# A change to a kernel

A Trainium2 kernel in raw Bass. Each change is traced through the code before it is run; then its result is given, and at the end why.

## The inputs

From the reference program:

~~~python
D_MODEL = 1024
BATCH = 1
SEQ = 256
DEPTH = 2
GRID_W = 64
ROPE_THETA = 10000.0
BLK = 128
N_BRANCH = 4
HEAD_DIM = 64
BRANCH_W = 512
LN_EPS = 1e-5
NEG_INF = -1e30
SWA_HEADS = 8
SWA_KV_HEADS = 2
SWA_WINDOW = 128
MLA_HEADS = 8
MLA_Q_RANK = 384
MLA_KV_RANK = 256
MLA_NOPE = 64
MLA_ROPE = 32
MLA_V = 64
DIFF_HEADS = 4
DIFF_QK = 64
DIFF_V = 128
NAT_HEADS = 8
NAT_KR_MAX = 8
NAT_KC = 16
PEER_HEADS = 8
PEER_NKEYS = 128
PEER_EXPERTS = PEER_NKEYS * PEER_NKEYS
PEER_DKEY = 256
PEER_TOPK = 16
PEER_TOK_BLK = 128
DN_ALPHA = (2 * DEPTH) ** 0.25
DN_BETA = (8 * DEPTH) ** -0.25
IN_WIDTHS = (
    SWA_HEADS * HEAD_DIM, SWA_KV_HEADS * HEAD_DIM, SWA_KV_HEADS * HEAD_DIM,
    MLA_Q_RANK, MLA_KV_RANK, MLA_ROPE,
    DIFF_HEADS * 2 * DIFF_QK, DIFF_HEADS * 2 * DIFF_QK, DIFF_HEADS * DIFF_V,
    NAT_HEADS * HEAD_DIM, NAT_HEADS * HEAD_DIM, NAT_HEADS * HEAD_DIM,
)
IN_SPLITS = tuple(int(v) for v in np.cumsum(IN_WIDTHS)[:-1])
D_IN = int(sum(IN_WIDTHS))
D_FF = 2816
def setup_inputs(seed=0):
    out = dict(first_inputs(seed))
    for name, value in second_inputs(seed + 1).items():
        if name != "x":
            out[name + "_2"] = value
    return out
def setup_inputs(seed=0):
    import zlib
    import numpy as np
    out = dict(_drawn_inputs(seed))
    spreads = {}
    factors = {'ada_b': 4.914,
     'swa_sink': 8.0,
     'mla_q_norm': 8.0,
     'mla_q_up': 7.953,
     'mla_kv_norm': 8.0,
     'mla_kv_up': 3.57,
     'diff_lambda_q1': 8.0,
     'diff_lambda_k1': 8.0,
     'diff_lambda_q2': 8.0,
     'diff_lambda_k2': 8.0,
     'diff_subln': 8.0,
     'nat_rpb': 8.0,
     'w_gate': 2.84,
     'ada_b_2': 3.763,
     'norm_mix_2': 8.0,
     'norm_ffn_2': 6.911,
     'gdn_norm_2': 8.0,
     'pool_scale_2': 2.851,
     'att_q_norm_2': 8.0,
     'att_k_norm_2': 8.0,
     'ffn_conv_b_2': 24.926}
    for name, (base, spread) in spreads.items():
        noise = np.random.default_rng([zlib.crc32(name.encode()), seed]).standard_normal(out[name].shape)
        drawn = base * np.exp(spread * noise) if base else spread * noise
        out[name] = jnp.asarray(drawn.astype(out[name].dtype))
    for name, factor in factors.items():
        out[name] = (out[name] * factor).astype(out[name].dtype)
    return out
~~~

## The kernel

This version passes the check below. Parts that the changes do not touch are left out, as marked.

~~~python
import itertools
import math
from contextlib import ExitStack, contextmanager
import concourse.bass as bass
from concourse import mybir
F32 = mybir.dt.float32
U32 = mybir.dt.uint32
FR = mybir.dt.float32r
ACT = mybir.ActivationFunctionType
ALU = mybir.AluOpType
AX = mybir.AxisListType
REDUCE = bass.bass_isa.ReduceOp
P = 128
D = 1024
T = 256
TB = T // P
KD = D // P
DEPTH = 2
NEG = -1e30
LN_EPS = 1e-5
RMS_EPS = 1e-6
# ... lines 22 to 31 left out
class Chain:
    def __init__(self, engine, sem, base=0):
        self.engine, self.sem, self.base, self.n = engine, sem, base, 0
# ... lines 35 to 38 left out
class Stage:
    def __init__(self, nc, name, stack):
        self.nc, self.name, self.stack, self.sems = nc, name, stack, []
    def sb(self, name, shape, dt=F32):
        return self.stack.enter_context(self.nc.sbuf_tensor(f"{self.name}_{name}", shape, dt))
    def ps(self, name, shape, dt=F32):
        return self.stack.enter_context(self.nc.psum_tensor(f"{self.name}_{name}", shape, dt))
    def sem(self, name):
        s = self.stack.enter_context(self.nc.semaphore(f"{self.name}_{name}"))
        self.sems.append(s)
        return s
@contextmanager
def stage(nc, name):
    with ExitStack() as stack:
        s = Stage(nc, name, stack)
        yield s
        for sem in s.sems:
            nc.gpsimd.sem_clear(sem)
        nc.all_engine_barrier()
def row_of(dram_row):
    return dram_row.partition_broadcast(P)
def rows_first(w):
    return w.rearrange("(k p) n -> p k n", p=P)
class Ahead:
    def __init__(self, nc, stack, name, shapes, slots, sources=None, tiles=None, side="left"):
        self.sources = sources
        def tile(n, shape):
            return stack.enter_context(nc.sbuf_tensor(f"{name}_{n}", shape, F32, side=side))
        self.tiles = tiles or [[tile(f"w{j}_{u}", shape) for j, shape in enumerate(shapes)] for u in range(slots)]
        self.loaded = [stack.enter_context(nc.semaphore(f"{name}_loaded{u}")) for u in range(slots)]
        self.slots, self.adds = slots, 16 * len(shapes)
# ... lines 70 to 72 left out
    def load(self, sync, n, slot, sources):
        for tile, src in zip(self.tiles[slot], sources(n)):
            sync.dma_start(tile[:], src).then_inc(self.loaded[slot], 16)
class Room:
    def __init__(self, memory):
        self.memory, self.at = memory, 0
    def tile(self, *sizes):
        n = math.prod(sizes)
        flat = self.memory[:, self.at:self.at + n]
        self.at += n
        names = "abcd"[:len(sizes)]
        return flat.rearrange(f"p ({' '.join(names)}) -> p {' '.join(names)}", **dict(zip(names, sizes))) if len(sizes) > 1 else flat
class Parts:
    def __init__(self, nc, stack, name, shape):
        self.hi = stack.enter_context(nc.sbuf_tensor(f"{name}_hi", shape, FR))
        self.lo = stack.enter_context(nc.sbuf_tensor(f"{name}_lo", shape, FR))
    def write_hi(self, act, at, value):
        return act.activation(self.hi[at], value, ACT.Copy)
    def write_lo(self, dve, at, value):
        return dve.tensor_tensor(self.lo[at], value, self.hi[at].bitcast(F32), ALU.subtract)
class SharedParts(Parts):
    def __init__(self, hi, lo):
        self.hi, self.lo = hi, lo
# ... lines 96 to 99 left out
class Pieces:
    K = 4
    def __init__(self, s, pre, name, NW):
        self.pre = pre
        s.sems += pre.loaded
        self.parts = [Parts(s.nc, s.stack, f"{s.name}_{name}{v}", [P, self.K, NW]) for v in range(2)]
        self.hi_done, self.split, self.used = s.sem(name + "_hi_done"), s.sem(name + "_split"), s.sem(name + "_used")
    def load(self, sync, q, slot):
        sync.wait_ge(self.split, q - (self.pre.slots - 1))
        self.pre.load(sync, q, slot, self.pre.sources)
    def hi(self, act, q, slot, v, loads):
        act.wait_ge(self.pre.loaded[slot], loads * 16)
        act.wait_ge(self.used, q + 1)
        self.parts[v].write_hi(act, slice(None), self.pre.tiles[slot][0][:]).then_inc(self.hi_done, 1)
    def lo(self, dve, q, slot, v, loads):
# ... lines 115 to 227 stand in the diff
        self.silu, self.ada_w, self.ada_b, self.mods = silu, ada_w, ada_b, mods
        self.w = room.tile(2, 2, self.CW)
        self.bias = room.tile(self.CW)
        self.acc = room.tile(self.CW)
        self.total = self.w[:, 0, 0]
        self.w_in = [s.sem("mod_w_in0"), s.sem("mod_w_in1")]
        self.ready, self.added, self.summed = s.sem("mod_ready"), s.sem("mod_added"), s.sem("mod_summed")
        self.bias_in, self.stored = s.sem("mod_bias_in"), s.sem("mod_stored")
        self.begun = s.sem("mod_begun")
    def begin_vector(self, dve):
        dve.memset(self.bias[:], 0.0).then_inc(self.ready, 1)
        dve.sem_inc(self.added, 1)
    def begin_pool(self, pool):
        pool.sem_inc(self.summed, 1)
    def begin_act(self, act):
        act.sem_inc(self.stored, 16)
    def load(self, sync, unit, m, col, q):
        at = bass.ds(col, self.CW)
        if q == 0:
            sync.wait_ge(self.ready, 1)
            sync.wait_ge(self.added, unit * KD + 1)
            sync.wait_ge(self.stored, unit * 16 + 16)
            sync.dma_start(self.bias[0:1], self.ada_b[m].unsqueeze(0)[:, at]).then_inc(self.bias_in, 16)
# ... lines 251 to 271 left out
MIX_COLS, FFN_COLS = 0, 3 * D
MIX_GATE, FFN_GATE = 2 * D, 5 * D
def stay_awake(pe, out, left, right, times):
    for _ in range(times):
        pe.matmul(out, left, right, start=True, stop=True)
class TurnedNorm:
    def __init__(self, s, g, x, row, gain_cols, uP, uT, u, banks):
        self.g, self.x, self.row, self.gain_cols, self.rms = g, x, row, gain_cols, gain_cols is not None
        self.uP, self.uT, self.u = uP, uT, u
        self.ps = banks.rearrange("p b h (k t) -> p b (h k) t", k=KD // 2)
        self.st = s.sb("norm_st", [P, TB, 2, 6])
        self.mv = s.sb("norm_mv", [P, TB, 2])
        self.sd = s.sb("norm_sd", [P, TB, 1])
        self.rstd = s.sb("norm_rstd", [P, TB, 1])
        self.minus = s.sb("norm_minus", [P, 1])
        self.gain = s.sb("norm_gain", [P, KD])
        self.scale = s.sb("norm_scale", [P, KD])
        self.rows = s.sb("norm_rows", [2 * KD, P])
        self.cols = s.sb("norm_cols", [P, 2 * KD])
        self.row_in, self.gain_in, self.row_turned, self.cols_done = (s.sem("norm_row_in"), s.sem("norm_gain_in"),
                                                                      s.sem("norm_row_turned"), s.sem("norm_cols_done"))
        self.stats_done, self.root_done, self.rstd_done = s.sem("norm_stats_done"), s.sem("norm_root_done"), s.sem("norm_rstd_done")
        self.u_done = [s.sem(f"norm_u_done{b}") for b in range(TB)]
        self.turned, self.uT_vector, self.uT_act, self.hi_done = (s.sem("norm_turned"), s.sem("norm_uT_vector"),
                                                                  s.sem("norm_uT_act"), s.sem("norm_hi_done"))
    def load(self, sync):
        sync.dma_start(self.rows[:], self.row.rearrange("(k p) -> k p", p=P)).then_inc(self.row_in, 16)
        if self.rms:
            sync.dma_start(self.gain[:], self.gain_cols).then_inc(self.gain_in, 16)
# ... lines 301 to 308 stand in the diff
                mm = pe.transpose(self.ps[:, b, k], self.u[:, b, k * P:(k + 1) * P], self.g.ident[:])
            mm.then_inc(self.turned, 1)
    def columns(self, dve, link):
        dve.wait_ge(self.row_turned, 1)
        link(dve.tensor_copy(self.cols[:], self.ps[:, 0, 0, 0:2 * KD]))
        link(dve.tensor_scalar_add(self.scale[:], self.cols[:, KD:2 * KD], 1.0))
        if self.rms:
            dve.wait_ge(self.gain_in, 16)
            link(dve.tensor_tensor(self.scale[:], self.scale[:], self.gain[:], ALU.mult))
        dve.sem_inc(self.cols_done, 1)
    def stats(self, dve, link, b):
        x, sd = self.x, self.sd[:, b]
        if self.rms:
            dve.tensor_tensor_reduce(out=self.u[:, b], in0=x[:, b], in1=x[:, b], scale=1.0 / D, scalar=RMS_EPS,
                                     op0=ALU.mult, op1=ALU.add, accum_out=sd).then_inc(self.stats_done, 1)
        else:
# ... lines 325 to 327 left out
            dve.tensor_scalar_add(sd, self.mv[:, b, 1:2], LN_EPS).then_inc(self.stats_done, 1)
    def root(self, act, b):
        act.wait_ge(self.stats_done, b + 1)
        act.activation(self.sd[:, b], self.sd[:, b], ACT.Sqrt).then_inc(self.root_done, 1)
    def first_factors(self, dve, link):
# ... lines 333 to 338 left out
    def first_rows(self, act):
        act.wait_ge(self.rstd_done, 1)
        act.activation(self.u[:, 0], self.x[:, 0], ACT.Identity, bias=0.0 if self.rms else self.minus[:],
                       scale=self.rstd[:, 0]).then_inc(self.u_done[0], 1)
    def second_rows(self, dve, link):
        dve.wait_ge(self.root_done, 2)
        link(dve.reciprocal(self.rstd[:, 1], self.sd[:, 1]))
        for h in range(2):
# ... lines 347 to 352 left out
            ins.then_inc(self.u_done[1], 1)
    def half_on_vector(self, dve, b):
        dve.wait_ge(self.turned, 2 * b + 1)
        for k in range(0, 4):
            ins = dve.tensor_scalar(self.uT[:, k, b * P:(b + 1) * P], self.ps[:, b, k], self.scale[:, k:k + 1], self.cols[:, k:k + 1],
                                    ALU.mult, ALU.add)
        ins.then_inc(self.uT_vector, 1)
    def half_on_act(self, act, b):
        act.wait_ge(self.turned, 2 * b + 2)
        act.wait_ge(self.cols_done, 1)
        for k in range(4, KD):
            ins = act.activation(self.uT[:, k, b * P:(b + 1) * P], self.ps[:, b, k], ACT.Identity, bias=self.cols[:, k:k + 1],
                                 scale=self.scale[:, k:k + 1])
        ins.then_inc(self.uT_act, 1)
    def high(self, act, b):
        for h, done in enumerate((self.uT_vector, self.uT_act)):
            act.wait_ge(done, b + 1)
            at = (slice(None), slice(h * 4, h * 4 + 4), slice(b * P, (b + 1) * P))
            self.uP.write_hi(act, at, self.uT[at]).then_inc(self.hi_done, 1)
    def low(self, dve, b):
        for h in range(2):
# ... lines 374 to 471 stand in the diff
        pe.wait_ge(ready, b + 1)
        for c0 in range(0, chunks, 4):
            for c in range(c0, min(c0 + 4, chunks)):
                mm = pe.transpose(ps[:, bank, (c - c0) * P:(c - c0 + 1) * P], src[:, b, c * P:(c + 1) * P], ident[:])
            mm.then_inc(turned, 1)
            bank += 1
def turn_out(act, ps, dst, chunk0, chunks, turned, done=None, first=0):
    bank = first
    for b in range(TB):
        for c0 in range(0, chunks, 4):
            n = min(4, chunks - c0)
            act.wait_ge(turned, bank - first + 1)
# ... lines 484 to 488 left out
def weight_pieces(w, NW):
    cols = rows_first(w)
# ... lines 491 to 500 left out
def project_and_prepare(nc, name, g, xP, pre, proj, scratch, qsw, q_gain, kv_gain, q_up, kv_up, mq, mkv, kcat, rope64, rope32):
    NW, HALVES, CHUNKS = IN_W, 2, len(IN_ORDER)
# ... lines 503 to 506 left out
    with stage(nc, name) as s:
        pieces = Pieces(s, pre, "piece", NW)
        gain = s.sb("gain", [P, Q_RANK + KV_RANK])
# ... lines 510 to 514 left out
        sd = s.sb("sd", [P, TB, 2])
        rstd = s.sb("rstd", [P, TB, 2])
        ps = s.ps("ps", [P, 2, TB, 512])
# ... lines 518 to 521 left out
        gain_in, tab_in = s.sem("gain_in"), s.sem("tab_in")
        link_v, sums_done, root_done = s.sem("link_v"), s.sem("sums_done"), s.sem("root_done")
        cn_done, turned, cnT_done = s.sem("cn_done"), s.sem("turned"), s.sem("cnT_done")
# ... lines 525 to 688 left out
    STEPS = [(k, h) for k in KINDS for h in (range(0, 8, 2) if k == "mla" else range(4))]
# ... lines 690 to 750 left out
        mask_in, bias_in, row_in = s.sem("mask_in"), s.sem("bias_in"), s.sem("row_in")
        link_v, link_d, lam_sum, lam_exp, bias_done = (s.sem("link_v"), s.sem("link_d"), s.sem("lam_sum"),
                                                       s.sem("lam_exp"), s.sem("bias_done"))
        turned, qkT_done, qk_done = s.sem("turned"), s.sem("qkT_done"), s.sem("qk_done")
# ... lines 755 to 1037 left out
    CW, QUARTERS = 512, 4
    def __init__(self, s, units, silu, ada_w, ada_b, row_out, first):
        self.units, self.silu, self.first, self.row_out = units, silu, first, row_out
        self.cols, self.bias_row = rows_first(ada_w), ada_b.unsqueeze(0)
        self.w = s.sb("mod_w", [P, self.QUARTERS, 2, self.CW])
        self.bias = s.sb("mod_bias", [P, 2, self.CW])
        self.acc = s.sb("mod_acc", [P, 2, self.CW])
        self.total = s.sb("mod_total", [P, 2, self.CW])
        self.w_in = [s.sem(f"mod_w_in{q}") for q in range(self.QUARTERS)]
        self.bias_in = [s.sem(f"mod_bias_in{v}") for v in range(2)]
        self.ready, self.added, self.summed = s.sem("mod_ready"), s.sem("mod_added"), s.sem("mod_summed")
        self.begun = s.sem("mod_begun")
        self.stored = [s.sem(f"mod_stored{v}") for v in range(2)]
    def at(self, n):
        return slice(self.first + n * self.CW, self.first + (n + 1) * self.CW)
    def begin_vector(self, dve):
        dve.memset(self.bias[:], 0.0).then_inc(self.ready, 1)
# ... lines 1055 to 1063 left out
        acc = self.acc[:, n % 2]
# ... lines 1065 to 1084 left out
    def end_sync(self, sync):
        for v in range(2):
            sync.wait_ge(self.stored[v], 16 * ((self.units + 1 - v) // 2))
# ... lines 1088 to 1090 left out
    HK = Pieces.K // 2
    STEPS = D // NW * NB
    with stage(nc, name) as s:
        pieces = Pieces(s, pre, "piece", NW)
        work = MergeModulation(s, *mod)
        sig = s.sb("sig", [P, 2, TB, NW])
        part = s.sb("part", [P, TB, NW])
        ps_g = s.ps("ps_g", [P, 2, TB, NW])
        ps_b = s.ps("ps_b", [P, 2, TB, NW])
        sig_done, added, link_v = s.sem("sig_done"), s.sem("added"), s.sem("link_v")
# ... lines 1101 to 1137 left out
            def _(pool):
                for n in range(work.units):
                    work.sum(pool, n)
# ... lines 1141 to 1191 left out
    def __init__(self, s, x, y, gate_row, g_row, b_row, room=None):
        self.x, self.y, self.rows = x, y, (g_row, b_row)
        self.gate_row, self.gate_in = gate_row, s.sem("gate_in")
        room = room or Room(s.sb("rows", [P, (3 + TB) * D])[:])
        self.gate, self.g, self.b, self.r = room.tile(D), room.tile(D), room.tile(D), room.tile(TB, D)
        self.st = s.sb("st", [P, TB, 2, 6])
        self.mv = s.sb("mv", [P, TB, 2])
        self.sd = s.sb("sd", [P, TB, 1])
        self.rows_in, self.stats_done, self.root_done = s.sem("rows_in"), s.sem("stats_done"), s.sem("root_done")
    def load(self, sync):
        sync.dma_start(self.gate[:], row_of(self.gate_row)).then_inc(self.gate_in, 16)
        sync.dma_start(self.g[:], row_of(self.rows[0])).then_inc(self.rows_in, 16)
        sync.dma_start(self.b[:], row_of(self.rows[1])).then_inc(self.rows_in, 16)
    def root(self, act, b):
        act.wait_ge(self.stats_done, b + 1)
        act.activation(self.sd[:, b], self.sd[:, b], ACT.Sqrt).then_inc(self.root_done, 1)
    def weigh(self, dve, link, b, h):
        at = slice(h * 512, (h + 1) * 512)
# ... lines 1210 to 1212 left out
        link(dve.scalar_tensor_tensor(out=r, in0=self.x[:, b, at], scalar=DN_ALPHA, in1=r, op0=ALU.mult, op1=ALU.add))
# ... lines 1214 to 1219 left out
        link(dve.scalar_tensor_tensor(out=self.r[:, b], in0=self.r[:, b], scalar=self.mv[:, b, 0:1], in1=self.g[:],
                                      op0=ALU.subtract, op1=ALU.mult))
# ... lines 1222 to 1224 left out
        link(dve.scalar_tensor_tensor(out=self.x[:, b], in0=self.r[:, b], scalar=self.sd[:, b], in1=self.b[:],
                                      op0=ALU.mult, op1=ALU.add))
class GatedSum:
    def __init__(self, s, x, y, gate_row):
        self.x, self.y, self.gate_row = x, y, gate_row
        self.t = s.sb("t", [P, TB, D])
        self.gate = s.sb("gate", [P, D])
        self.gate_in = s.sem("gate_in")
    def load(self, sync):
        sync.dma_start(self.gate[:], row_of(self.gate_row)).then_inc(self.gate_in, 16)
    def weigh(self, dve, link, b, h):
        at = slice(h * 512, (h + 1) * 512)
# ... lines 1237 to 1243 left out
def turn_project_norm(nc, name, g, src, pre, x, gate_row, ln_rows, row, gain_cols, uP, uT, ahead, room=None, spare=None):
# ... lines 1245 to 1253 left out
        parts = [parts_of(q) for q in range(NQ)]
        hi_done, split = s.sem("hi_done"), s.sem("split")
# ... lines 1256 to 1259 left out
        norm = TurnedNorm(s, g, x, row, gain_cols, uP, uT, res.r if ln_rows else res.t, ps_t[:])
        turned, src_hi, src_done = s.sem("turned"), s.sem("src_hi"), s.sem("src_done")
        link_v, y_done = s.sem("link_v"), s.sem("y_done")
        with nc.Block() as block:
            @block.sync
            def _(sync):
                res.load(sync)
                norm.load(sync)
                for first in ahead:
                    first(sync)
# ... lines 1270 to 1366 left out
    WIDE, NARROW = 4, 4
# ... lines 1368 to 1393 left out
        row = s.sb("row", [P, 2, GRP, NKEYS])
        col = s.sb("col", [P, 2, GRP, NKEYS])
# ... lines 1396 to 1399 left out
        ps = s.ps("ps", [P, TB, 512])
# ... lines 1401 to 1405 left out
        link_v, shifted, exp_done, slots_done, turned = (s.sem("link_v"), s.sem("shifted"), s.sem("exp_done"),
                                                         s.sem("slots_done"), s.sem("turned"))
# ... lines 1408 to 1620 left out
    HK = KD // 2
    with stage(nc, name) as s:
        pre = Ahead(nc, s.stack, name, [[P, KD, P]], RING, sources, [[kept[:, j * IN_RING // RING:(j + 1) * IN_RING // RING].rearrange("p n t -> p (n t)").rearrange("p (k c) -> p k c", k=KD)] for j in range(RING)])
# ... lines 1624 to 1638 left out
        work = SpreadModulation(s, Room(kept[:, IN_RING:].rearrange("p n t -> p (n t)")), silu, *ada, mods)
# ... lines 1640 to 1644 left out
        assert sum(count for _, _, count in spread) == ROUNDS and TILES == ROUNDS * ROUND and RING == 2 and EARLY % RING == 0
# ... lines 1646 to 1717 left out
            def _(pool):
                def step(h, u, loads, unit, m, col):
                    if m is not None and u == 4:
                        work.sum(pool, unit)
                work.begin_pool(pool)
                rounds(pool, step)
# ... lines 1724 to 1813 left out
            uT = s.sb("uT", [P, KD, T])
        res = Residual(s, x, y, gate_row, *ln_rows)
        ps = s.ps("ps", [P, TB, 2, 4 * P])
        norm = TurnedNorm(s, g, x, row, gain_cols, uP, uT, res.r, ps[:])
        link_v = s.sem("link_v")
        with nc.Block() as block:
            @block.sync
            def _(sync):
                res.load(sync)
                norm.load(sync)
                for first in ahead:
                    first(sync)
            @block.tensor
            def _(pe):
                norm.turn_rows(pe)
                for b in range(TB):
                    norm.turn(pe, b)
                stay_awake(pe, y[:, 0, 0:T], g.ident[:], x[:, 0, 0:T], 7)
# ... lines 1832 to 1867 left out
    def __init__(self, nc, stack, name, wanted):
        self.tile = {n: stack.enter_context(nc.sbuf_tensor(f"{name}_{n}", shape, F32)) for n, (shape, src) in wanted.items()}
        self.sources = {n: src for n, (shape, src) in wanted.items()}
        self.loaded, self.all = stack.enter_context(nc.semaphore(f"{name}_loaded")), 16 * len(wanted)
# ... lines 1872 to 1886 left out
        ones = s.sb("ones", [P, P])
# ... lines 1888 to 1903 left out
        link_v, link_a, sq_done, n_done, root_done = s.sem("link_v"), s.sem("link_a"), s.sem("sq_done"), s.sem("n_done"), s.sem("root_done")
# ... lines 1905 to 2144 left out
            def _(sync):
                for first in ahead:
                    first(sync)
# ... lines 2148 to 2375 left out
            def _(sync):
                for q in range(pre.slots, CHUNKS * HALVES):
                    sync.wait_ge(pieces.split, q - (pre.slots - 1))
                    pre.load(sync, divmod(q, HALVES), q % pre.slots, pre.sources)
# ... lines 2380 to 2487 left out
            def _(pool):
                pool.wait_ge(in_, 32)
                for h in range(ATT_H):
                    if h >= 2:
                        pool.wait_ge(stt_done, h - 1)
                    pool.tensor_scalar(bias[:, h % 2], bias0[:], slope[:, h:h + 1], 1.0, ALU.mult, ALU.mult).then_inc(bias_done, 1)
# ... lines 2494 to 2599 left out
def conv_ffn(nc, name, g, hP, pre, pre_d, taps_d, bias_d, x, gate_row, following=None):
# ... lines 2601 to 2605 left out
    with stage(nc, name) as s:
# ... lines 2607 to 2646 left out
        with nc.Block() as block:
# ... lines 2648 to 2651 left out
                def load(n, slot):
                    sync.wait_ge(up_split, n * 2 + (2 - 2 * RING))
                    pre.load(sync, n, slot, pre.sources)
                    sync.wait_ge(down_split, n * 2 + (2 - 2 * RING))
                    pre_d.load(sync, n, slot, pre_d.sources)
# ... lines 2657 to 2695 left out
            def _(act):
# ... lines 2697 to 2701 left out
                def silu(n, slot, loads):
# ... lines 2703 to 2706 left out
                    act.activation(si[:, slot % 2], cv[:, slot % 2], ACT.Silu,
                                   bias=bias[:, bass.ds(n, 1)]).then_inc(silu_done, 1)
# ... lines 2709 to 2730 left out
            def _(dve):
# ... lines 2732 to 2770 left out
                for b in range(TB):
                    for h in range(2):
                        res.weigh(dve, link, b, h)
                    if norm:
                        norm.stats(dve, link, b)
                    if norm and b == 0:
                        norm.columns(dve, link)
                        norm.first_factors(dve, link)
                if norm:
                    norm.half_on_vector(dve, 0)
                    norm.second_rows(dve, link)
                    norm.low(dve, 0)
                    norm.half_on_vector(dve, 1)
# ... lines 2784 to 2798 stand in the diff
        with nc.Block() as block:
            @block.sync
            def _(sync):
                sync.dma_start(out.rearrange("a (b p) d -> p (a b) d", p=P), x[:]).then_inc(stored, 16)
                sync.wait_ge(stored, 16)
def first_mixer(nc, g, a, l, x, uP, mod, start, following):
    with ExitStack() as stack:
        merged = stack.enter_context(nc.sbuf_tensor(f"merged{l}", [P, TB, D], F32))
        with ExitStack() as middle:
            outP = Parts(nc, middle, f"branchT{l}", [P, 16, T])
            w_gate, w_branch = ([a[n][l][j] for j in range(4)] for n in ("w_gate", "w_branch"))
            turns = middle.enter_context(nc.sbuf_tensor(f"turns{l}", [P, MergeWeights.PER * Pieces.K * MergeWeights.NW], F32))
# ... lines 2811 to 2813 left out
            with ExitStack() as inner:
                def tile(name, shape):
                    return inner.enter_context(nc.sbuf_tensor(f"{name}{l}", shape, F32))
                proj = tile("proj", [P, TB, D_IN])
                room = Room(turns[:])
                qsw = room.tile(TB, 512)
                mq = room.tile(TB, MLA_H * MLA_QK)
                mkv = room.tile(TB, MLA_H * 2 * NOPE)
                kcat = room.tile(TB, MLA_H, MLA_QK)
# ... lines 2823 to 2829 stand in the diff
                attend(nc, f"attend{l}", g, proj, qsw, mq, mkv, kcat, tile("branches", [P, TB, 2048]), (a["k_swa_mask"], a["k_nat_mask"]),
                       a["nat_rpb"][l], a["swa_sink"][l],
                       [a[f"diff_lambda_{n}"][l] for n in ("q1", "k1", "q2", "k2")], a["k_lam"][l],
                       a["diff_subln"][l], outP, merge_w.first)
            out_w = out_weights(nc, middle, f"mix_out{l}", a["w_out"][l])
            merge_branches(nc, f"merge{l}", uP, outP, merge_w, merged, mod, out_w.first)
            turn_project_norm(nc, f"mix_out{l}", g, merged, out_w, x, a["mods"][l][MIX_GATE:MIX_GATE + D],
                              (a["ln1_g"][l], a["ln1_b"][l]), *following(), Room(turns[:]), outP)
def expert_layer(nc, g, a, l, x, uP, spread, mod, start, summing):
    with ExitStack() as stack:
# ... lines 2840 to 2843 left out
        def following():
            uT = choice.enter_context(nc.sbuf_tensor(f"choice_uT{l}", [P, KD, T], F32, side="right"))
# ... lines 2846 to 2850 left out
        uT, wq = chosen_from
        slotT = stack.enter_context(nc.sbuf_tensor(f"slotT{l}", [P, 3, T], F32))
        with ExitStack() as inner:
            kept = inner.enter_context(nc.sbuf_tensor(f"kept{l}", [P, EARLY, T], F32))
            table = inner.enter_context(nc.sbuf_tensor(f"gate_table{l}", [P, NKEYS, T], F32))
# ... lines 2856 to 2860 left out
            room = Room(table[:].rearrange("p n t -> p (n t)"))
# ... lines 2862 to 2868 left out
def even_mixer(nc, g, a, x, uP, start, gate_row, following):
    with ExitStack() as stack:
        out = stack.enter_context(nc.sbuf_tensor("even_out", [P, TB, D], F32))
        out_w = out_weights(nc, stack, "even_proj", a["ev_w_out_2"][0])
        with ExitStack() as inner:
            def tile(name, shape):
                return inner.enter_context(nc.sbuf_tensor(name, shape, F32))
# ... lines 2876 to 2880 left out
            rows = Rows(nc, inner, "delta_rows", {"tri": ([P, P], a["k_tri"]), "mask": ([P, 15, P], a["k_gdn"]),
# ... lines 2882 to 2884 left out
            with ExitStack() as early:
                uT = early.enter_context(nc.sbuf_tensor("even_uT", [P, KD, T], F32))
# ... lines 2887 to 2896 left out
def odd_mixer(nc, g, a, x, uP, pre, ring, gate_row, following):
    with ExitStack() as stack:
        out = stack.enter_context(nc.sbuf_tensor("odd_out", [P, TB, D], F32))
        out_w = out_weights(nc, stack, "odd_proj", a["od_w_out_2"][0])
        with ExitStack() as inner:
            proj = inner.enter_context(nc.sbuf_tensor("qkv", [P, TB, 3 * ATT_G * D], F32))
# ... lines 2903 to 2908 left out
def two_blocks(nc, a, out):
    g = Shared()
    a["mods"] = nc.dram_tensor("modulations", (2 * DEPTH, 6 * D), F32, kind="Internal").ap()
    spreads = ([(0, FFN_GATE, 2), (1, 0, 12), (3, 0, 4)], [(2, 0, 12), (3, 2 * D + 1536, 5), (None, 0, 1)])
    with ExitStack() as stack:
        def sb(name, shape):
            return stack.enter_context(nc.sbuf_tensor(name, shape, F32))
        g.ident = sb("ident", [P, P])
        g.iota = sb("iota", [P, NKEYS])
# ... lines 2918 to 2932 stand in the diff
                residual_norm_turn(nc, f"ffn_out{done}", g, x, y, a["mods"][done][FFN_GATE:FFN_GATE + D],
                                   (a["ln2_g"][done], a["ln2_b"][done]), row, gain_cols, uP, uT, ahead)
                summing.close()
            mod = (units, g.silu[:, of // 2], a["ada_w_all"][of], a["ada_b_all"][of], a["mods"][of], 2 * D)
            y = expert_layer(nc, g, a, l, x, uP, spreads[l], mod, start, summing)
        rows = [a["mods"][DEPTH + i] for i in range(2)]
        lists, rings = ExitStack(), ExitStack()
        def feed_forward(i):
            ups = Ahead(nc, rings, f"up_{i}", [[P, KD, 2, P]], 4, lambda n: [a["ffn_w_up_2"][i][n]], side="right")
# ... lines 2942 to 2967 left out
def shape_constants():
# ... lines 2969 to 2991 left out
    return {
        "k_ident": np.eye(128, dtype=f),
        "k_iota": np.tile(a.astype(f), (128, 1)),
# ... lines 2995 to 3060 left out
~~~

## The check

Each version is built for the chip and then run in the instruction-level simulator with its race detector on. The run must end, and the outputs must be finite and agree with the reference within bounds. A version can fail by a data race, a semaphore race, a deadlock, NaN or inf, wrong values, a read of memory that it has not written, or a refusal by the build. The simulator fills memory that was never written with NaN and refuses most reads of bytes that still belong to an earlier tile.

## Change 1, to the kernel above

~~~diff
--- before.py
+++ after.py
@@ -115,113 +115,6 @@
         dve.wait_ge(self.hi_done, q + 1)
         dve.wait_ge(self.pre.loaded[slot], loads * 16)
         self.parts[v].write_lo(dve, slice(None), self.pre.tiles[slot][0][:]).then_inc(self.split, 1)
-class NextModulation:
-    def __init__(self, s, steps, parts, silu, ada_w, ada_b, row_out, first=0, width=6 * D):
-        self.STEPS, self.PARTS, self.CW = steps, parts, width // (steps * parts)
-        self.FIRST, self.BANKS = first, width // 512
-        self.dram = None, rows_first(ada_w), ada_b.unsqueeze(0), row_out
-        self.act8 = silu
-        self.w = s.sb("mod_w", [P, self.PARTS, KD, self.CW])
-        self.bias = s.sb("mod_bias", [P, self.PARTS, self.CW])
-        self.acc = s.sb("mod_acc", [P, width])
-        self.ones = s.sb("mod_ones", [P, 1])
-        self.ready = s.sem("mod_ready")
-        self.w_in = [s.sem(f"mod_w_in{u}") for u in range(self.PARTS)]
-        self.used, self.link = s.sem("mod_used"), s.sem("mod_link")
-        self.row_ps, self.row_done = s.sem("mod_row_ps"), s.sem("mod_row_done")
-        self.stored = [s.sem(f"mod_stored{v}") for v in range(2)]
-        self.row = s.sb("mod_row", [1, 2, 512])
-    def begin_vector(self, dve):
-        dve.memset(self.ones[:], 1.0)
-        dve.memset(self.bias[:], 0.0).then_inc(self.ready, 1)
-        dve.sem_inc(self.used, self.PARTS)
-    def load(self, sync, n):
-        for u in range(self.PARTS):
-            self.load_part(sync, n, u)
-    def load_part(self, sync, n, u):
-        col = n * (self.PARTS * self.CW) + (self.FIRST + u * self.CW)
-        sync.wait_ge(self.used, n * self.PARTS + (u + 1))
-        if isinstance(n, int) and n == 0 and u == 0:
-            sync.wait_ge(self.ready, 1)
-        sync.dma_start(self.w[:, u], self.dram[1][:, :, bass.ds(col, self.CW)]).then_inc(self.w_in[u], 16)
-        sync.dma_start(self.bias[0:1, u], self.dram[2][:, bass.ds(col, self.CW)]).then_inc(self.w_in[u], 16)
-    def accumulate_pair(self, dve, n, u):
-        base = (n * self.PARTS + u) * KD
-        for k in range(KD):
-            for v in range(2):
-                if k == 0:
-                    dve.wait_ge(self.w_in[u + v], n * 32 + 32)
-                else:
-                    dve.wait_ge(self.link, base + (2 * k - 1 + v))
-                dst = self.acc[:, bass.ds((n * self.PARTS + (u + v)) * self.CW, self.CW)]
-                dve.scalar_tensor_tensor(out=dst, in0=self.w[:, u + v, k], scalar=self.act8[:, k:k + 1],
-                                         in1=self.bias[:, u + v] if k == 0 else dst, op0=ALU.mult,
-                                         op1=ALU.add).then_inc(self.link, 1)
-        dve.wait_ge(self.link, base + 2 * KD)
-        dve.sem_inc(self.used, 2)
-    def accumulate_part(self, dve, n, u):
-        for k in range(KD):
-            self.accumulate_chunk(dve, n, u, k)
-        self.close_part(dve, n, u)
-    def accumulate_chunk(self, dve, n, u, k):
-        part = n * self.PARTS + u
-        dst = self.acc[:, bass.ds(part * self.CW, self.CW)]
-        if k == 0:
-            dve.wait_ge(self.w_in[u], n * 32 + 32)
-        else:
-            dve.wait_ge(self.link, part * KD + k)
-        dve.scalar_tensor_tensor(out=dst, in0=self.w[:, u, k], scalar=self.act8[:, k:k + 1],
-                                 in1=self.bias[:, u] if k == 0 else dst, op0=ALU.mult, op1=ALU.add).then_inc(self.link, 1)
-    def close_part(self, dve, n, u):
-        dve.wait_ge(self.link, n * (self.PARTS * KD) + (u + 1) * KD)
-        dve.sem_inc(self.used, 1)
-    def end_tensor(self, pe, banks):
-        for j in range(self.BANKS):
-            pe.wait_ge(self.used, self.PARTS + -(-(j + 1) * 512 // self.CW))
-            if j >= len(banks):
-                pe.wait_ge(self.row_done, j - len(banks) + 1)
-            pe.matmul(banks[j % len(banks)][0:1, 0:512], self.ones[:], self.acc[:, j * 512:(j + 1) * 512],
-                      start=True, stop=True).then_inc(self.row_ps, 1)
-    def end_act(self, act, banks):
-        for j in range(self.BANKS):
-            act.wait_ge(self.row_ps, j + 1)
-            if j >= 2:
-                act.wait_ge(self.stored[j % 2], 16 * (j // 2))
-            act.activation(self.row[:, j % 2], banks[j % len(banks)][0:1, 0:512], ACT.Copy).then_inc(self.row_done, 1)
-    def end_sync(self, sync):
-        for j in range(self.BANKS):
-            sync.wait_ge(self.row_done, j + 1)
-            sync.dma_start(self.dram[3].unsqueeze(0)[:, self.FIRST + j * 512:self.FIRST + (j + 1) * 512], self.row[:, j % 2]).then_inc(self.stored[j % 2], 16)
-        for v in range(2):
-            sync.wait_ge(self.stored[v], 16 * ((self.BANKS + 1 - v) // 2))
-def first_modulation(nc, name, g, c_all, ada_w, ada_b, row_out):
-    with stage(nc, name) as s:
-        c16 = s.sb("c16", [P, 2, KD])
-        work = NextModulation(s, 1, 4, g.silu[:, 0], ada_w, ada_b, row_out, 0, 2 * D)
-        ps = s.ps("ps", [P, 4, 512])
-        banks = [ps[:, j] for j in range(4)]
-        c_in, silu_done = s.sem("c_in"), s.sem("silu_done")
-        with nc.Block() as block:
-            @block.sync
-            def _(sync):
-                sync.dma_start(c16[:, 0], c_all[0]).then_inc(c_in, 16)
-                sync.dma_start(c16[:, 1], c_all[2]).then_inc(c_in, 16)
-                work.load(sync, 0)
-                work.end_sync(sync)
-            @block.scalar
-            def _(act):
-                act.wait_ge(c_in, 32)
-                act.activation(g.silu[:], c16[:], ACT.Silu).then_inc(silu_done, 1)
-                work.end_act(act, banks)
-            @block.vector
-            def _(dve):
-                work.begin_vector(dve)
-                dve.wait_ge(silu_done, 1)
-                for u in range(0, work.PARTS, 2):
-                    work.accumulate_pair(dve, 0, u)
-            @block.tensor
-            def _(pe):
-                work.end_tensor(pe, banks)
 class SpreadModulation:
     CW = 512
     def __init__(self, s, room, silu, ada_w, ada_b, mods):
@@ -301,8 +194,9 @@
     def turn_rows(self, pe):
         pe.wait_ge(self.row_in, 16)
         pe.transpose(self.ps[:, 0, 0, 0:2 * KD], self.rows[:], self.g.ident[0:2 * KD, 0:2 * KD]).then_inc(self.row_turned, 1)
-    def turn(self, pe, b):
-        pe.wait_ge(self.cols_done, 1)
+    def turn(self, pe, b, after_columns=True):
+        if after_columns:
+            pe.wait_ge(self.cols_done, 1)
         for h in range(2):
             pe.wait_ge(self.u_done[b], h + 1 if b else 1)
             for k in range(h * 4, h * 4 + 4):
@@ -374,98 +268,124 @@
             dve.wait_ge(self.hi_done, 2 * b + h + 1)
             at = (slice(None), slice(h * 4, h * 4 + 4), slice(b * P, (b + 1) * P))
             self.uP.write_lo(dve, at, self.uT[at])
-def norm_turn(nc, name, g, x, row, gain_cols, uP, uT=None, ahead=()):
-    rms = gain_cols is not None
+def first_norm(nc, name, g, consts, c_all, x_in, ada_w, ada_b, x, uP, memory, ahead):
+    WIDE, SLIM, HK = 512, 256, KD // 2
+    SLIMS = D // SLIM
     with stage(nc, name) as s:
-        if uT is None:
-            uT = s.sb("uT", [P, KD, T])
-        uT_done, hi_done = s.sem("uT_done"), s.sem("hi_done")
+        c16 = s.sb("c16", [P, 2, KD])
+        room = Room(memory[0])
+        slim = [room.tile(KD, SLIM) for _ in range(SLIMS)]
+        wide = [Room(memory[1]).tile(KD, WIDE), s.sb("wide", [P, KD, WIDE])[:]]
+        acc = s.sb("acc", [P, 2, WIDE])
+        ones = s.sb("ones", [P, 1])
+        bias = s.sb("bias", [2 * KD, P])
         u = s.sb("u", [P, TB, D])
-        st = s.sb("st", [P, TB, 2, 6])
-        mv = s.sb("mv", [P, TB, 2])
-        sd = s.sb("sd", [P, TB, 1])
-        rstd = s.sb("rstd", [P, TB, 1])
-        gain = s.sb("gain", [P, KD])
-        scale = s.sb("scale", [P, KD])
-        rows = s.sb("rows", [2 * KD, P])
-        cols = s.sb("cols", [P, 2 * KD])
-        ps = s.ps("ps", [P, KD // 2, 2, T])
-        ps_m = s.ps("ps_m", [P, 512])
-        link_v, stats_done, root_done = s.sem("link_v"), s.sem("stats_done"), s.sem("root_done")
-        u_done, turned, gain_in, cols_done = s.sem("u_done"), s.sem("turned"), s.sem("gain_in"), s.sem("cols_done")
-        row_in, row_turned = s.sem("row_in"), s.sem("row_turned")
-        turned_used = s.sem("turned_used")
+        ps = s.ps("ps", [P, TB, 2, 4 * P])
+        ps_c = s.ps("ps_c", [P, 512])
+        ps_w = s.ps("ps_w", [P, 512])
+        norm = TurnedNorm(s, g, x, None, None, uP, s.sb("uT", [P, KD, T]), u, ps[:])
+        c_in, ident_in, iota_in, bias_in, x_in_done = s.sem("c_in"), s.sem("ident_in"), s.sem("iota_in"), s.sem("bias_in"), s.sem("x_in")
+        slim_in = [s.sem(f"slim_in{j}") for j in range(SLIMS)]
+        wide_in = [s.sem(f"wide_in{j}") for j in range(4)]
+        silu_done, ones_done, acc_done, link_v = s.sem("silu_done"), s.sem("ones_done"), s.sem("acc_done"), s.sem("link_v")
+        bias_turned, sums_done = s.sem("bias_turned"), s.sem("sums_done")
+        w = rows_first(ada_w)
         with nc.Block() as block:
             @block.sync
             def _(sync):
-                sync.dma_start(rows[:], row.rearrange("(k p) -> k p", p=P)).then_inc(row_in, 16)
-                if rms:
-                    sync.dma_start(gain[:], gain_cols).then_inc(gain_in, 16)
+                def load_wide(j):
+                    v, h = divmod(j, 2)
+                    at = slice(h * HK, (h + 1) * HK)
+                    sync.dma_start(wide[v][:, at], w[:, at, v * WIDE:(v + 1) * WIDE]).then_inc(wide_in[j], 16)
+                sync.dma_start(c16[:, 0], c_all[0]).then_inc(c_in, 16)
+                sync.dma_start(c16[:, 1], c_all[2]).then_inc(c_in, 16)
+                for j in range(SLIMS):
+                    load_wide(j)
+                    sync.dma_start(slim[j], w[:, :, D + j * SLIM:D + (j + 1) * SLIM]).then_inc(slim_in[j], 16)
                 for first in ahead:
                     first(sync)
+                sync.dma_start(g.iota[:], consts[1]).then_inc(iota_in, 16)
+                sync.wait_ge(iota_in, 16)
+            @block.tensor
+            def _(pe):
+                def slim_products(j):
+                    pe.wait_ge(slim_in[j], 16)
+                    for c in range(SLIM // P):
+                        at = KD + j * (SLIM // P) + c
+                        for k in range(KD):
+                            mm = pe.matmul(ps_c[:, at:at + 1], slim[j][:, k, c * P:(c + 1) * P], g.silu[:, 0, k:k + 1],
+                                           start=k == 0, stop=k == KD - 1)
+                    return mm
+                def wide_sums(v):
+                    pe.wait_ge(acc_done, v + 1)
+                    for c in range(WIDE // P):
+                        at = v * (WIDE // P) + c
+                        mm = pe.matmul(ps_c[:, at:at + 1], acc[:, v, c * P:(c + 1) * P], ones[:], start=True, stop=True)
+                    return mm
+                pe.wait_ge(ident_in, 16)
+                pe.wait_ge(bias_in, 16)
+                pe.transpose(ps_c[:, 2 * KD:4 * KD], bias[:], g.ident[0:2 * KD, 0:2 * KD]).then_inc(bias_turned, 1)
+                pe.wait_ge(silu_done, 1)
+                pe.wait_ge(ones_done, 1)
+                slim_products(0)
+                slim_products(1)
+                norm.turn(pe, 0, False)
+                wide_sums(0)
+                slim_products(2)
+                norm.turn(pe, 1, False)
+                slim_products(3)
+                wide_sums(1).then_inc(sums_done, 1)
+                stay_awake(pe, ps_w[:, 0:T], g.ident[:], x[:, 0, 0:T], 7)
+            @block.scalar
+            def _(act):
+                act.dma_start(g.ident[:], consts[0]).then_inc(ident_in, 16)
+                act.dma_start(bias[:], ada_b[0:2 * D].rearrange("(k p) -> k p", p=P)).then_inc(bias_in, 16)
+                act.dma_start(x[:], x_in).then_inc(x_in_done, 16)
+                act.wait_ge(c_in, 32)
+                act.activation(g.silu[:], c16[:], ACT.Silu).then_inc(silu_done, 1)
+                norm.root(act, 0)
+                norm.first_rows(act)
+                norm.root(act, 1)
+                norm.half_on_act(act, 0)
+                norm.high(act, 0)
+                norm.half_on_act(act, 1)
+                norm.high(act, 1)
             @block.vector
             def _(dve):
                 link = Chain(dve, link_v)
+                def add_up(j):
+                    v, h = divmod(j, 2)
+                    dve.wait_ge(wide_in[j], 16)
+                    for k in range(h * HK, (h + 1) * HK):
+                        scalar = g.silu[:, 0, k:k + 1]
+                        if k == 0:
+                            link(dve.tensor_scalar(acc[:, v], wide[v][:, k], scalar, None, ALU.mult))
+                        else:
+                            link(dve.scalar_tensor_tensor(out=acc[:, v], in0=wide[v][:, k], scalar=scalar, in1=acc[:, v],
+                                                          op0=ALU.mult, op1=ALU.add))
+                    if h:
+                        dve.sem_inc(acc_done, 1)
+                dve.memset(ones[:], 1.0).then_inc(ones_done, 1)
+                dve.wait_ge(silu_done, 1)
+                add_up(0)
+                dve.wait_ge(x_in_done, 16)
+                norm.stats(dve, link, 0)
+                add_up(1)
+                norm.stats(dve, link, 1)
+                norm.first_factors(dve, link)
+                add_up(2)
+                norm.second_rows(dve, link)
+                add_up(3)
+                dve.wait_ge(bias_turned, 1)
+                dve.wait_ge(sums_done, 1)
+                link(dve.tensor_copy(norm.cols[:], ps_c[:, 2 * KD:4 * KD]))
+                link(dve.tensor_tensor(norm.cols[:], norm.cols[:], ps_c[:, 0:2 * KD], ALU.add))
+                link(dve.tensor_scalar_add(norm.scale[:], norm.cols[:, KD:2 * KD], 1.0))
+                dve.sem_inc(norm.cols_done, 1)
                 for b in range(TB):
-                    if not rms:
-                        for h in range(2):
-                            link(dve.bn_stats(st[:, b, h, :], x[:, b, h * 512:(h + 1) * 512]))
-                        link(dve.bn_aggr(mv[:, b, :], st[:, b].rearrange("p a b -> p (a b)")))
-                        dve.tensor_scalar_add(sd[:, b, :], mv[:, b, 1:2], LN_EPS).then_inc(stats_done, 1)
-                    else:
-                        dve.tensor_tensor_reduce(out=u[:, b], in0=x[:, b], in1=x[:, b], scale=1.0 / D,
-                                                 scalar=RMS_EPS, op0=ALU.mult, op1=ALU.add,
-                                                 accum_out=sd[:, b, :]).then_inc(stats_done, 1)
-                dve.wait_ge(row_turned, 1)
-                link(dve.tensor_copy(cols[:], ps_m[:, 0:2 * KD]))
-                link(dve.tensor_scalar_add(scale[:], cols[:, KD:2 * KD], 1.0))
-                if rms:
-                    dve.wait_ge(gain_in, 16)
-                    link(dve.tensor_tensor(scale[:], scale[:], gain[:], ALU.mult))
-                dve.sem_inc(cols_done, 1)
+                    norm.half_on_vector(dve, b)
                 for b in range(TB):
-                    dve.wait_ge(root_done, b + 1)
-                    link(dve.reciprocal(rstd[:, b, :], sd[:, b, :]))
-                    if not rms:
-                        dve.tensor_scalar(u[:, b], x[:, b], mv[:, b, 0:1], rstd[:, b, :], ALU.subtract,
-                                          ALU.mult).then_inc(u_done, 1)
-                    else:
-                        dve.tensor_scalar(u[:, b], x[:, b], rstd[:, b, :], None, ALU.mult).then_inc(u_done, 1)
-                for k in range(0, KD, 2):
-                    dve.wait_ge(turned, k // 2 + 1)
-                    dve.tensor_scalar(uT[:, k], ps[:, k // 2, 0], scale[:, k:k + 1], cols[:, k:k + 1],
-                                      ALU.mult, ALU.add).then_inc(turned_used, 1)
-                for h in range(2):
-                    dve.wait_ge(hi_done, h + 1)
-                    uP.write_lo(dve, (slice(None), slice(h * 4, h * 4 + 4)), uT[:, h * 4:h * 4 + 4])
-            @block.scalar
-            def _(act):
-                for b in range(TB):
-                    act.wait_ge(stats_done, b + 1)
-                    act.activation(sd[:, b, :], sd[:, b, :], ACT.Sqrt).then_inc(root_done, 1)
-                act.wait_ge(cols_done, 1)
-                for k in range(1, KD, 2):
-                    act.wait_ge(turned, k // 2 + 1)
-                    act.wait_ge(turned_used, k // 2 + 1)
-                    act.activation(uT[:, k], ps[:, k // 2, 1], ACT.Identity, bias=cols[:, k:k + 1],
-                                   scale=scale[:, k:k + 1]).then_inc(uT_done, 1)
-                    if k % 4 == 3:
-                        act.wait_ge(uT_done, k // 2 + 1)
-                        act.wait_ge(turned_used, k // 2 + 1)
-                        uP.write_hi(act, (slice(None), slice(k - 3, k + 1)), uT[:, k - 3:k + 1]).then_inc(hi_done, 1)
-            @block.tensor
-            def _(pe):
-                pe.wait_ge(row_in, 16)
-                pe.transpose(ps_m[:, 0:2 * KD], rows[:], g.ident[0:2 * KD, 0:2 * KD]).then_inc(row_turned, 1)
-                pe.wait_ge(u_done, 1)
-                for k in range(KD):
-                    pe.transpose(ps[:, k // 2, k % 2, 0:P], u[:, 0, k * P:(k + 1) * P], g.ident[:])
-                pe.wait_ge(u_done, 2)
-                for k in range(KD):
-                    mm = pe.transpose(ps[:, k // 2, k % 2, P:T], u[:, 1, k * P:(k + 1) * P], g.ident[:])
-                    if k % 2:
-                        mm.then_inc(turned, 1)
-                stay_awake(pe, ps_m[:, T:2 * T], g.ident[:], x[:, 0, 0:T], 7)
+                    norm.low(dve, b)
 def turn_in(pe, ps, src, chunks, ident, ready, turned, first=0):
     bank = first
     for b in range(TB):
@@ -2784,15 +2704,6 @@
                     norm.low(dve, 1)
 class Shared:
     pass
-def load_tiles(nc, name, pairs):
-    with stage(nc, name) as s:
-        loaded = s.sem("loaded")
-        with nc.Block() as block:
-            @block.sync
-            def _(sync):
-                for tile, dram in pairs:
-                    sync.dma_start(tile, dram).then_inc(loaded, 16)
-                sync.wait_ge(loaded, 16 * len(pairs))
 def store_output(nc, x, out):
     with stage(nc, "store") as s:
         stored = s.sem("stored")
@@ -2823,7 +2734,8 @@
                 with ExitStack() as first:
                     cols = weight_pieces(a["w_in"][l], IN_W)
                     pre = Ahead(nc, first, f"in{l}", [[P, Pieces.K, IN_W]], 4, lambda q: cols((IN_ORDER[q // 2], q % 2)))
-                    start(a["mods"][l][MIX_COLS:MIX_COLS + 2 * D], None, None, [pre.first])
+                    start(a["mods"][l][MIX_COLS:MIX_COLS + 2 * D], None, None, [pre.first],
+                          (proj[:].rearrange("p b n -> p (b n)"), turns[:]))
                     project_and_prepare(nc, f"in_proj{l}", g, uP, pre, proj, merged[:].rearrange("p b d -> p (b d)"), qsw,
                                         a["mla_q_norm"][l], a["mla_kv_norm"][l], a["mla_q_up"][l], a["mla_kv_up"][l],
                                         mq, mkv, kcat, a["k_rope64"], a["k_rope32"])
@@ -2918,15 +2830,14 @@
         g.silu = sb("silu", [P, 2, KD])
         x = sb("x", [P, TB, D])
         uP = Parts(nc, stack, "uP", [P, KD, T])
-        load_tiles(nc, "load", [(g.ident[:], a["k_ident"]), (g.iota[:], a["k_iota"]), (x[:], a["x"])])
-        first_modulation(nc, "mod0", g, a["c_all"], a["ada_w_all"][0], a["ada_b_all"][0], a["mods"][0])
         summing = ExitStack()
         y = None
         for l in range(DEPTH):
             of, units = ((0, 6), (3, 3))[l]
-            def start(row, gain_cols, uT, ahead):
+            def start(row, gain_cols, uT, ahead, memory):
                 if l == 0:
-                    norm_turn(nc, "mix_norm0", g, x, row, gain_cols, uP, uT, ahead=ahead)
+                    first_norm(nc, "mix_norm0", g, (a["k_ident"], a["k_iota"]), a["c_all"], a["x"], a["ada_w_all"][0],
+                               a["ada_b_all"][0], x, uP, memory, ahead)
                 else:
                     end_experts(l - 1, row, gain_cols, uT, ahead)
             def end_experts(done, row, gain_cols, uT, ahead):
~~~

### Trace

1. The hunks, in order.
 - `NextModulation` and `first_modulation` go, with their DRAM store of `mods[0][0:2D]`.
 - `TurnedNorm.turn` gains `after_columns=True`, guarding the wait on `cols_done`.
 - `norm_turn` is replaced by `first_norm`. New here: `c16`, `slim` views in `memory[0]`, one `wide` view in `memory[1]` and one own tile, `acc`, `ones`, `bias`, `u`, `uT`; PSUM `ps`, `ps_c`, `ps_w`; about 32 semaphores including those of `TurnedNorm`.
 - `load_tiles` goes.
 - `first_mixer` passes `(proj flat, turns[:])` to `start`.
 - `two_blocks` drops the two early stages, and `start` takes `memory`.

2. Removed store: who still reads `mods[0][0:2D]`? For layer 0 `start` ignores `row`. `mod` begins at `2 * D` and spans 6 units of 512, so 2D..5D. `spreads[0]` starts with `(0, FFN_GATE, 2)`, so 5D..6D. Printed readers of row 0 use `MIX_GATE` = 2D and `FFN_GATE` = 5D. Nothing printed reads the first 2D columns. `g.silu`, formerly written by `first_modulation`, is now written by `act.activation(g.silu[:], c16[:], ACT.Silu)`, both halves.

3. Sizes of the borrowed memory. D_IN = 512+128+128+384+256+32+6*512 = 4512, so `proj` holds 9024 floats. Four slim tiles of 8*256 take 8192: inside. `turns` already serves `qsw` 1024 + `mq` 1536 + `mkv` 2048 + `kcat` 1536 = 6144 floats. The wide view needs 4096: inside. Both are idle in this stage: `proj` and those views get their contents from `project_and_prepare`, after the stage's barrier, and `merge_w.first` is only issued by `attend`. `pre` has its own tiles, so `pre.first` does not land on them.

4. Space. The stage's large tiles are `wide` 16 KiB, `acc` 4, `u` 8, `uT` 8, about 38 KiB with the small ones. The next stage, under the same outer tiles, already takes 32 KiB for `pieces` if IN_W is 512, plus a 2.5 KiB `gain` and more. IN_W and some tiles are left out, so the total cannot be formed. PSUM: `ps` is 2*2*2 KiB = 4 banks, plus one each for `ps_c` and `ps_w`: 6 of 8.

5. Column mapping. Slims: `at = KD + j * 2 + c`, j=0 gives 8, 9; j=1 gives 10, 11; j=3 gives 14, 15, from weights D + j*256, the scale half. Wides: `at = v * 4 + c`, 0..3 then 4..7, from weights 0..1023. Bias `[16, 128]` transposed to `ps_c[:, 16:32]` has column k = `ada_b[k*128+p]`. Every column 0..31 is written once. A slim product contracts partitions for each k with `silu[:, 0, k]`. A wide sum adds over k on VectorE in `acc`, then over partitions with `ones`. Both are the same product, and the (k p) order matches `rows_first`.

6. PSUM bits in `ps_c`. Each group runs k=0 with `start`, to k=7 with `stop`, before the next column begins on the same queue. The page "PSUM — Partial Sum Buffer" of the Trainium skill says a first matmul clears bits over the bank, not data. Could a later start disturb an open sum? None is open: `norm.turn` comes between whole `slim_products` calls and writes other banks. Finished columns keep their data.

7. Who touches `ps_c` beside TensorE? VectorE reads only after `dve.wait_ge(sums_done, 1)`, attached to the last matmul into `ps_c`. Matmuls complete in program order by the TensorE page, so slims 0..3 and `wide_sums(0)` are finished as well. `stay_awake` follows, but writes `ps_w`. No bank conflict. `tensor_tensor(norm.cols, norm.cols, ps_c[:, 0:2*KD])` has one PSUM input, which is legal.

8. Dropping the `cols_done` wait in `turn`. That wait protected `ps[:, 0, 0, 0:16]`, where `turn_rows` puts its row. Here `turn_rows` is not called and the columns live in `ps_c`. Other callers keep the default True. With the wait kept, PE would block before its own sums, so False is needed here.

9. DMA waits. Sync: c16 twice on `c_in`, ACT waits 32. `slim_in[j]` has one DMA each, PE waits 16; `wide_in[j]` one each, VectorE waits 16. Wides: j=0 is v0 h0, j=1 v0 h1, j=2 v1 h0, j=3 v1 h1; `add_up(j)` divides the same way. ACT queue: ident, bias and x have their own semaphores, waited by PE, PE and VectorE. Iota is waited by sync. Nothing is in flight on a stage semaphore when it is cleared.

10. First reads of `x`. `stats(0)` follows `dve.wait_ge(x_in_done, 16)`. ACT's `first_rows` reads x after `rstd_done`, which VectorE raises after the stats. PE's `stay_awake` reads x without its own wait. Is that ordered? PE has passed `u_done[0]`, which came from `first_rows`, behind VectorE's wait. The chain closes it. `g.ident` is covered by `ident_in`.

11. `acc` hazards. In `add_up`, each op goes through `link`. The body of `Chain` is left out; its use before `dve.sem_inc(self.cols_done, 1)` in `columns` has the same form as before `dve.sem_inc(acc_done, 1)`. k=0 initialises `acc[:, v]` with `tensor_scalar` only when h=0, and k=4 continues it. PE reads `acc[:, 0]` while VectorE writes `acc[:, 1]`: disjoint columns. `ones` is covered by `ones_done`.

12. Deadlock walk.
 - VectorE: ones, silu, add 0, x, stats 0, add 1 (`acc_done` 1), stats 1, first factors, add 2, second rows (`root_done` 2), add 3 (`acc_done` 2), `bias_turned`, `sums_done`, `cols_done`, halves, lows.
 - ACT: silu, root 0 (`stats_done` 1), first rows (`rstd_done`), root 1 (`stats_done` 2), half 0 (`turned` 2, `cols_done`).
 - PE: slims 0, 1, turn 0 (`u_done[0]`), wide 0 (`acc_done` 1), slim 2, turn 1 (`u_done[1]` 1, 2), slim 3, wide 1 (`acc_done` 2), `sums_done`.

 No wait before VectorE's `sums_done` depends on `cols_done`: ACT meets `cols_done` only after first rows and root 1, which are all that VectorE needs. `first_factors` is partly left out; its wait can only be root 0, since `stats_done` and `root_done` are its inputs in sequence. No cycle.

13. Tail. `turned` reaches 1, 2 for b=0 and 3, 4 for b=1. `half_on_vector(0)` and `(1)` want 1 and 3, ACT wants 2 and 4. VectorE reads the h=0 banks and ACT the h=1 banks: disjoint. `high(0)` needs `uT_vector` 1 and `uT_act` 1; `low(0)` needs `hi_done` 1, 2; `low(1)` needs 3, 4. VectorE issues both halves before any low, so ACT is never starved.

14. Signatures. `rms` is False as `gain_cols` is None; `row` None is only touched in `load`, not called. `start` receives five arguments from `first_mixer`, and its else branch passes four on to `end_experts(l - 1, ...)`. The body of `even_mixer` and its call are left out, but this `start` at l=1 would end the layer-0 experts again, so it is not a fitting argument there.

15. Weighing. No fault follows from the printed lines. The riskiest new access is VectorE's read of `ps_c` while PE still works, closed by `sums_done` on the last matmul into that bank; next is x in `stay_awake`, closed through `u_done[0]`. The remaining doubt lies in the space total and hidden callers. A pass is forecast.

Verdict before the run: it passes the check (chance of passing: 88 in 100).

### Result

The version passed the check. It also gave the right result on a Trainium2 chip.

## Why change 1 passed

A near version failed with a data race:

~~~text
PsumBankConflict: PSUM bank conflict (core 0): DVE READ(mix_norm0_ps_c) and the earlier PE WRITE(mix_norm0_ps_c) both use PSUM bank 4, partitions 0-31, and nothing orders them: the earlier instruction is PE instruction #96 and engine DVE is only synchronized with PE instructions through #89.
Prior Instruction I-179 :  PE Matmult out=[dt.float32@mix_norm0_ps_c_set+256:[[512, 128], [1, 256]]] in=[dt.float32@x_set:[[2048, 128], [1, 256]], dt.float32@ident_set:[[128, 128], [1, 128]]] start_tensor_calc=True stop_tensor_calc=True tile_size=(128, 128) tile_position=(0, 0) 
[cut]
~~~

From that version to this one:

~~~diff
--- before.py
+++ after.py
@@ -283,4 +283,5 @@
         ps = s.ps("ps", [P, TB, 2, 4 * P])
         ps_c = s.ps("ps_c", [P, 512])
+        ps_w = s.ps("ps_w", [P, 512])
         norm = TurnedNorm(s, g, x, None, None, uP, s.sb("uT", [P, KD, T]), u, ps[:])
         c_in, ident_in, iota_in, bias_in, x_in_done = s.sem("c_in"), s.sem("ident_in"), s.sem("iota_in"), s.sem("bias_in"), s.sem("x_in")
@@ -335,5 +336,5 @@
                 slim_products(3)
                 wide_sums(1).then_inc(sums_done, 1)
-                stay_awake(pe, ps_c[:, T:2 * T], g.ident[:], x[:, 0, 0:T], 7)
+                stay_awake(pe, ps_w[:, 0:T], g.ident[:], x[:, 0, 0:T], 7)
             @block.scalar
             def _(act):
~~~

The easiest place to break is VectorE's read of `ps_c`. It starts after `dve.wait_ge(sums_done, 1)`, while PE goes straight on to `stay_awake`, whose matmuls signal nothing. What keeps the read safe is `ps_w = s.ps("ps_w", [P, 512])` with `stay_awake(pe, ps_w[:, 0:T], ...)`. The filler then writes another bank, and every write to `ps_c` lies at or before the matmul that raises `sums_done`.

The near version wrote the filler to `ps_c[:, T:2 * T]`. Its message shows a PE write at offset 256, 256 columns wide, against a DVE read of the same tensor in bank 4. VectorE is synchronised through PE #89 and the writer is #96. The gap is seven instructions, the `7` of `stay_awake`, so #89 is likely the last wide sum. The bytes are disjoint: the reads take columns 0 to 31.

The deciding rule is bank by quadrant, not address. The message states it, and the Trainium skill's PSUM page says the same: a TensorE write and a VectorE read of one bank and quadrant at once raise `PSUM_COLLISION`. So the near version would be exposed on a chip as well (not run). The passing version ran correctly on one.

The trace in hindsight. The forecast was right. Step 7 decided it: it places the last write to `ps_c` at `sums_done` and notes that `stay_awake` "writes `ps_w`". Recounted: 32 semaphores, D_IN 4512, 9024 floats of `proj` against 8192 for the slims, 6 PSUM banks. Step 12 rested on a guess about left-out lines of `first_factors`, step 11 on the unprinted body of `Chain`, step 14 on the unseen `even_mixer`, step 3 on unseen callers for `merge_w.first`. The pass settles for this program the doubts of steps 4, 11, 12 and 14: it fits, its links hold, it ends, and the calls match.

To carry over. When filler matmuls that signal nothing follow the matmul whose semaphore releases a VectorE read, check that they write a different PSUM bank from the one being read; disjoint columns of the same bank and quadrant do not help.
